# A change to a kernel

A Trainium2 kernel in raw Bass. Each change is traced through the code before it is run; then its result is given, and at the end why.

## The inputs

From the reference program:

~~~python
D_MODEL = 1024
BATCH = 1
SEQ = 1024
DEPTH = 1
MEM_LEN = 256
EPS = 1e-6
CONV_WIDTH = 3
A_WIDTH = D_MODEL // 2
HEAD_DIM = 64
ATTN_WIDTH = D_MODEL // 2
N_Q_HEADS = ATTN_WIDTH // HEAD_DIM
N_KV_HEADS = N_Q_HEADS // 4
KV_WIDTH = N_KV_HEADS * HEAD_DIM
WINDOW = 128
BLOCK = 128
ROPE_THETA = 500000.0
ROT_DIM = HEAD_DIM // 4
MEM_HEADS = 4
MEM_HEAD_DIM = D_MODEL // 8
MEM_WIDTH = MEM_HEADS * MEM_HEAD_DIM
N_BRANCHES = 3
IN_SIZES = (A_WIDTH, A_WIDTH, A_WIDTH, A_WIDTH,
            ATTN_WIDTH, KV_WIDTH, KV_WIDTH, ATTN_WIDTH,
            MEM_WIDTH, MEM_WIDTH,
            N_BRANCHES * D_MODEL)
IN_WIDTH = sum(IN_SIZES)
kernel_name = "hybrid_gated_conv_swa_memxattn_block"
_drawn_inputs = setup_inputs
def setup_inputs(seed: int = 0) -> dict:
    key = jax.random.key(seed)
    ks = jax.random.split(key, 14)
    f32 = jnp.float32
    nrm = lambda k, shape, fan_in: jax.random.normal(k, shape, f32) * (fan_in ** -0.5)
    gain = lambda k, shape: 1.0 + 0.05 * jax.random.normal(k, shape, f32)
    return {
        "x": jax.random.normal(ks[0], (BATCH, SEQ, D_MODEL), f32),
        "mem": jax.random.normal(ks[1], (BATCH, MEM_LEN, D_MODEL), f32),
        "g_pre": gain(ks[2], (DEPTH, D_MODEL)),
        "w_in": nrm(ks[3], (DEPTH, D_MODEL, IN_WIDTH), D_MODEL),
        "w_conv": nrm(ks[4], (DEPTH, CONV_WIDTH, A_WIDTH), CONV_WIDTH),
        "attn_sink": 0.5 * jax.random.normal(ks[5], (DEPTH, N_Q_HEADS), f32),
        "g_mem": gain(ks[6], (DEPTH, D_MODEL)),
        "w_mem_kv": nrm(ks[7], (DEPTH, D_MODEL, 2 * MEM_WIDTH), D_MODEL),
        "w_up_a": nrm(ks[8], (DEPTH, A_WIDTH, D_MODEL), A_WIDTH),
        "w_up_b": nrm(ks[9], (DEPTH, ATTN_WIDTH, D_MODEL), ATTN_WIDTH),
        "w_up_m": nrm(ks[10], (DEPTH, MEM_WIDTH, D_MODEL), MEM_WIDTH),
        "w_out": nrm(ks[11], (DEPTH, D_MODEL, D_MODEL), D_MODEL),
        "g_post": gain(ks[12], (DEPTH, D_MODEL)),
    }
def setup_inputs(seed=0):
    import zlib
    import numpy as np
    out = dict(_drawn_inputs(seed))
    spreads = {}
    factors = {'attn_sink': 64.0, 'g_mem': 8.0, 'w_up_b': 5.012}
    for name, (base, spread) in spreads.items():
        noise = np.random.default_rng([zlib.crc32(name.encode()), seed]).standard_normal(out[name].shape)
        drawn = base * np.exp(spread * noise) if base else spread * noise
        out[name] = __import__('jax').numpy.asarray(drawn.astype(out[name].dtype))
    for name, factor in factors.items():
        out[name] = (out[name] * factor).astype(out[name].dtype)
    return out
~~~

## The kernel

This version passes the check below. Parts that the changes do not touch are left out, as marked.

~~~python
from contextlib import ExitStack
import numpy as np
import concourse.bass as bass
from concourse import mybir
P = 128
D = 1024
SEQ = 1024
KC = D // P
NB = SEQ // P
HALF = 512
AW = D // 2
AC = AW // P
HEAD = 64
GROUP = 4
HEADS = 8
MEM = 256
MHEADS = 4
# ... lines 18 to 20 left out
ROT = HEAD // 4
BANKS = (2, 0, 1)
HC = KC // 2
# ... lines 24 to 35 left out
PAIRS = len(TILES)
P_DIRECT, P_SPILL, P_ATT, P_CONV = 3, 3, 4, PAIRS - 2 * AC
SILU = (3, 4, 3 + AC // 2 + KC, 4 + AC // 2 + KC)
P_LAST = PAIRS - 1
ATT_GROUPS = 2 * NB
M_STEPS = 16
B11, T3, T2, T4, B21, T1, B22 = range(7)
H_OF = {"P1": B11, "P2": B21, "P3": B22, "P4": T4, "P5": T1, "P6": T2, "P7": T3}
A11, A12, A21, A22, S1, S2, S4 = range(7)
# ... lines 45 to 59 left out
NS = len(ORDER)
N_DIRECT = 4 * P_DIRECT
PRODUCTS = [slot for slot in ORDER[N_DIRECT:] if slot[0] != "m"]
BANK_AT = {slot: n for n, slot in enumerate(PRODUCTS)}
SPLITS = (T3, T2, T4, T1)
RING = 4
# ... lines 66 to 72 stand in the diff
MX0, MNH0, MNL0, MSQ0, MST0, MK0, MV0 = 0, 2048, 4096, 8192, 12288, 6144, 8192
# ... lines 74 to 76 left out
YA_ORDER = (2, 0, 1, 3)
# ... lines 78 to 85 left out
H_BLOCKS = [(idx, j, at + j * HALF) for idx, at in ((B11, B11F), (B21, B21F), (B12, B12F), (B22, B22F))
            for j in range(HC)]
# ... lines 88 to 93 stand in the diff
    def __init__(self, eng, sem):
        self.eng, self.sem, self.count = eng, sem, 0
    def link(self, ins):
        self.count += 1
        ins.then_inc(self.sem, 1)
        self.eng.wait_ge(self.sem, self.count)
def at_least(eng, sem, count):
    if count > 0:
        eng.wait_ge(sem, count)
def hybrid_layer(nc, x, mem, w8, wup, wmem, wout, g_pre, g_mem, g_post, w_conv, sink,
                 cos, sin, mask, ident_in, out):
    ctx = ExitStack()
    with ctx:
# ... lines 107 to 110 left out
        def sem(name):
            return ctx.enter_context(nc.semaphore(name))
# ... lines 113 to 121 left out
        spots = sb("spots", [P, 7, HALF])
        snaps = sb("snaps", [P, 3, HALF])
# ... lines 124 to 127 left out
        wconv = sb("wconv", [P, 3, AC])
# ... lines 129 to 136 left out
        def f32(at, width):
            return area[:, at:at + width]
# ... lines 139 to 146 left out
        pt_lo = f32r(PTL0, 3 * HALF).rearrange("p (j n) -> p j n", j=3)
# ... lines 148 to 155 stand in the diff
        mn_hi = f32r(MNH0, KC * MEM).rearrange("p (k m) -> p k m", k=KC)
        mn_lo = f32r(MNL0, KC * MEM).rearrange("p (k m) -> p k m", k=KC)
        m_spots = f32(MST0, 4 * HALF).rearrange("p (n w) -> p n w", n=4)
        mk_hi = f32r(MK0, MHEADS * MEM).rearrange("p (h m) -> p h m", h=MHEADS)
        mk_lo = f32r(MK0 + MHEADS * MEM, MHEADS * MEM).rearrange("p (h m) -> p h m", h=MHEADS)
# ... lines 161 to 168 left out
        conv_cu, conv_t, conv_sig = f32(CU0, SEQ + 2), f32(CT0, SEQ), f32(CSIG0, SEQ)
# ... lines 170 to 178 left out
        wo_of = [wo_tiles(hc, B21), wo_tiles(hc, T2)]
        mb = hc[:, B22, :, :, :].rearrange("p n k s -> p (n k s)").rearrange("p (b n k q) -> p b n k q", b=2, n=2, k=KC)
# ... lines 181 to 184 left out
        sa = psum("sa", [P, 3, HALF])
        pv = psum("pv", [P, HALF])
        spare = [sa[:, 0, :], sa[:, 1, :], sa[:, 2, :], pv[:, :]]
        tile_banks = [pm[:, 0, :], pm[:, 1, :], sa[:, 0:2, :].rearrange("p n s -> p (n s)")]
# ... lines 189 to 195 stand in the diff
            n = BANK_AT[(p, name)] % 4
# ... lines 197 to 204 left out
            return f32(SIG0 + n % 2 * HALF, HALF)
# ... lines 206 to 220 stand in the diff
        s_made, hi_made, lo_made, slot_done = sem("s_made"), sem("hi_made"), sem("lo_made"), sem("slot_done")
        a_made, b_made, c_made, d_made = sem("a_made"), sem("b_made"), sem("c_made"), sem("d_made")
        c11, c12, c21, c22 = sem("c11"), sem("c12"), sem("c21"), sem("c22")
# ... lines 224 to 232 left out
        mem_turned, mn_made, mk_hi_made, mk_lo_made, mv_made = (sem("mem_turned"), sem("mn_made"), sem("mk_hi_made"),
                                                                sem("mk_lo_made"), sem("mv_made"))
# ... lines 235 to 239 left out
        cz_sig, ya_made, ya_hi_made, ya_lo_made = sem("cz_sig"), sem("ya_made"), sem("ya_hi_made"), sem("ya_lo_made")
# ... lines 241 to 245 left out
        wo_hi_made, wo_lo_made = sem("wo_hi_made"), sem("wo_lo_made")
        up_half_done, out_half_done, out_done = sem("up_half_done"), sem("out_half_done"), sem("out_done")
        mb_hi_made, mb_lo_made = sem("mb_hi_made"), sem("mb_lo_made")
# ... lines 249 to 279 left out
        def _(sp):
            def load_spot(j, p):
                if 0 < p <= P_DIRECT:
                    sp.wait_ge(lo_made, AT[(p - 1, DIRECT[j])] + 1)
                elif p > P_DIRECT:
                    last = {A11: "P1", A12: "P2", A21: "P7", A22: "P4"}[j]
                    sp.wait_ge(lo_made, AT[(p - 1, last)] + 1)
                    sp.wait_ge(s_made, 4 * (p - 1 - P_DIRECT) + {A11: 3, A12: 4, A21: 3, A22: 1}[j])
                if p == PAIRS:
                    src = wup[j]
# ... lines 290 to 303 stand in the diff
                for g in range(2):
                    own, other = slice(g * HEAD, (g + 1) * HEAD), slice((1 - g) * HEAD, (2 - g) * HEAD)
                    if c is None:
                        sp.dma_start(kh_d[own, g, :], rope_hi_f32[own, :]).then_inc(k_stored, 16)
                        sp.dma_start(kh_d[other, g, :], rope_hi_f32[own, :]).then_inc(k_stored, 16)
                    else:
                        sp.dma_start(q_d[:, own, g, c, :].rearrange("b p q -> p b q"),
                                     rope_hi_f32[own, :].rearrange("p (b q) -> p b q", b=NB)).then_inc(q_stored, 16)
                        sp.dma_start(q_d[:, other, g, c, :].rearrange("b p q -> p b q"),
                                     rope_lo_f32[own, :].rearrange("p (b q) -> p b q", b=NB)).then_inc(q_stored, 16)
                if c is None:
                    sp.dma_start(kl_d, rope_lo_f32).then_inc(k_stored, 16)
# ... lines 316 to 325 left out
            for dst, src in ((gmem[:, :], g_mem), (wconv[:, :, :], w_conv), (sinkb[:, :], sink), (maskb[:, :], mask)):
                sp.dma_start(dst, src).then_inc(small_landed, 16)
            for j in (A11, A21, A12, A22):
                load_spot(j, 1)
# ... lines 330 to 352 stand in the diff
                else:
# ... lines 354 to 367 left out
            def load_sb(i):
                if i == 0:
                    for j in range(4):
                        sp.wait_ge(raw_stored[j], 16 * 2)
                else:
                    sp.wait_ge(yb_made, i)
                sp.dma_start(s_b.rearrange("p (c q) -> p c q", c=AC),
                             raw_d[T_ZB - T_GA:T_ZB - T_GA + AC, :, i * P:(i + 1) * P].rearrange("c p q -> p c q")
                             ).then_inc(sb_landed, 16)
# ... lines 377 to 408 left out
            def store_block(p, step):
# ... lines 410 to 422 stand in the diff
                    if name + 4 < M_STEPS:
# ... lines 424 to 427 left out
                    continue
# ... lines 429 to 435 stand in the diff
                        for n in range(4):
                            load_m(n)
                elif name == "P2":
# ... lines 439 to 446 stand in the diff
                        store_cross(i - 1)
# ... lines 448 to 453 stand in the diff
                        load_block((gr + 1) // 2)
                    if gr == ATT_GROUPS - 1:
# ... lines 456 to 461 stand in the diff
                store_block(p, name)
            store_cross(NB - 1)
            sp.wait_ge(ob_stored, 16 * NB)
            def load_gate(g):
                if g < 2:
                    sp.wait_ge(mpv_done, NB)
# ... lines 468 to 522 left out
        def _(pool):
            def low_part(n):
                pool.wait_ge(hi_made, n + 1)
                nc.gpsimd.tensor_tensor(ring[:, n % RING, 1, :], operand(n), ring[:, n % RING, 0, :].bitcast(F32),
                                        ALU.subtract).then_inc(lo_made, 1)
# ... lines 528 to 538 left out
            def rope_low(j):
                pool.wait_ge(rope_hi, j + 1)
                nc.gpsimd.tensor_tensor(rope_lo_r, rotated(j), rope_hi_f32, ALU.subtract).then_inc(rope_lo, 1)
# ... lines 542 to 546 left out
            low_part(3)
            for n in range(4, 2 * KC, 2):
# ... lines 549 to 556 stand in the diff
                low_of_combination(T3, j)
            low_part(8)
            for j in (0, 2):
# ... lines 560 to 572 stand in the diff
            for j in (0, 2):
                low_of_combination(T1, j)
# ... lines 575 to 589 left out
        def _(pe):
# ... lines 591 to 611 left out
            def first_pair():
                for n in range(2 * KC):
# ... lines 614 to 620 left out
                    for side in range(2):
# ... lines 622 to 626 left out
                        mm = direct(0, name, half, kk % HC, tile_bank(side), kk == 0, kk == KC - 1)
                        if half == 1 and kk % HC == HC - 1:
                            mm.then_inc(slot_done, 1)
            def direct_pair(p):
                for side in range(2):
                    t = 2 * p + side
# ... lines 633 to 639 stand in the diff
                        pe.wait_ge(hi_made, n + 1)
                        pe.wait_ge(lo_made, n + 1)
                        for half in range(2):
                            for k in range(HC):
                                mm = direct(p, name, half, k, tile_bank(t), c == 0 and k == 0, c == 1 and k == HC - 1)
                        mm.then_inc(slot_done, 1)
            def strassen(p, name):
                n, idx = AT[(p, name)], H_OF[name]
                at = BANK_AT[(p, name)]
                if at >= 4:
                    before, earlier = PRODUCTS[at - 4]
                    pe.wait_ge({"P1": a_made, "P2": c11, "P6": b_made, "P7": c_made, "P4": c21, "P5": d_made,
# ... lines 652 to 658 stand in the diff
                    pe.wait_ge(comb_pool, 2 * (SPLITS.index(idx) + 1))
                    pe.wait_ge(comb_dve, 2 * (SPLITS.index(idx) + 1))
                product(n, lambda k: hc[:, idx, 0, k, :], lambda k: hc[:, idx, 1, k, :],
                        bank_of(p, name)).then_inc(slot_done, 1)
            def turn_x(n, pairs=(0, 1)):
                half, k = divmod(n, KC)
                for b in [2 * pair + b for pair in pairs for b in range(2)]:
                    if half and b % 2 == 0:
                        pe.wait_ge(xs_made, 3 + b // 2)
                    at = X0 + (4 * half + b) * D + k * P
# ... lines 669 to 677 left out
            def scores(gr):
# ... lines 679 to 683 left out
                for h in range(GROUP):
# ... lines 685 to 687 left out
# ... lines 688 to 694 stand in the diff
                    pe.matmul(sa[:, b, 0:WIN], q_stack[:, g, h, :], kwin_lo[:, g, :],
                              start=False, stop=True).then_inc(scored, 1)
            def turn_probs(gr):
                pe.wait_ge(p_ready, gr + 1)
                for j, bank in enumerate(BANKS):
                    for h in range(GROUP):
                        mm = pe.transpose(sa[:, bank, h * P:(h + 1) * P], probs[:, h, j * P:(j + 1) * P], ident[:, :])
# ... lines 702 to 714 left out
            def turn_mem(n):
# ... lines 716 to 720 left out
                for kk in range(2):
                    for b in range(2):
                        k = 2 * n + kk
                        mm = pe.transpose(sa[:, n % 3, kk * MEM + b * P:kk * MEM + (b + 1) * P],
                                          memx[:, b, k * P:(k + 1) * P], ident[:, :])
                mm.then_inc(mem_turned, 1)
            def mem_step(i):
# ... lines 728 to 731 left out
                if i < 8:
# ... lines 733 to 741 stand in the diff
                        pe.matmul(bank, hi, mn_hi[:, kk, :], start=(kk == 0), stop=False)
                        pe.matmul(bank, hi, mn_lo[:, kk, :], start=False, stop=False)
                        mm = pe.matmul(bank, lo, mn_hi[:, kk, :], start=False, stop=(kk == KC - 1))
                else:
# ... lines 746 to 751 stand in the diff
                        at = slice(b * P, (b + 1) * P)
                        pe.matmul(bank, mn_hi[:, k, at], hi, start=(k == 0), stop=False)
                        pe.matmul(bank, mn_hi[:, k, at], lo, start=False, stop=False)
                        mm = pe.matmul(bank, mn_lo[:, k, at], hi, start=False, stop=(k == KC - 1))
                mm.then_inc(slot_done, 1)
# ... lines 757 to 861 left out
            for g in range(2):
                up(g, YA_ORDER[3:], False, False, True).then_inc(slot_done, 1)
            for g in range(2, UPS):
                up(g, (0, 1, 2, 3), True, True, True).then_inc(slot_done, 1)
            def out_block(b):
                p = b % 2
                if b < 2:
# ... lines 869 to 887 stand in the diff
                out_block(b)
        @block.scalar
        def _(act):
            def high_part(n):
                wait_operand(act, n)
                at_least(act, slot_done, n - RING + 1)
                nc.scalar.activation(ring[:, n % RING, 0, :], operand(n), ACT.Copy).then_inc(hi_made, 1)
            def take_a(p):
# ... lines 896 to 902 stand in the diff
# ... lines 903 to 909 left out
            def high_of_h(n):
                idx, j, _ = H_BLOCKS[n]
                act.wait_ge(x_turned, n + 1)
                nc.scalar.activation(hc[:, idx, 0, j, :], spare[n % 4], ACT.Identity,
                                     scale=gpre[:, n % KC:n % KC + 1]).then_inc(h_hi_made, 1)
            def high_of_combination(idx):
                if idx == T1:
                    wait_slot(act, 2, "A21")
                for j in range(HC):
# ... lines 919 to 931 stand in the diff
# ... lines 932 to 955 left out
            def rope_high(j):
                act.wait_ge(roped, j + 1)
                if j == 0:
                    act.wait_ge(comb_hi, 2 * HC)
                else:
# ... lines 961 to 992 stand in the diff
                at_least(act, silu_made, n - 1)
                if n == 0:
                    act.wait_ge(comb_pool, 2 * len(SPLITS))
                    act.wait_ge(comb_dve, 2 * len(SPLITS))
                side, half = ((0, 0), (1, 0), (1, 1), (0, 1))[nth]
                nc.scalar.activation(sig_block(n), raw_block(side, half), ACT.Sigmoid).then_inc(sig_made, 1)
# ... lines 999 to 1039 left out
            def ya_high(nth):
# ... lines 1041 to 1043 left out
                nc.scalar.activation(y_of[0][:, nth, 0, :], src, ACT.Copy).then_inc(ya_hi_made, 1)
            for n, (p, name) in list(enumerate(ORDER))[N_DIRECT:]:
                if name == "P1":
                    take_a(p)
                high_part(n + RING)
# ... lines 1049 to 1055 stand in the diff
                        nc.scalar.copy(mv[:, 0, :], sa[:, 2, :])
                        nc.scalar.copy(mv[:, 1, :], pv[:, :]).then_inc(mv_made, 1)
                    continue
                gr, i = p - P_ATT, p - P_CONV
                if name == "P1":
# ... lines 1061 to 1067 stand in the diff
                        ya_high(0)
                        ya_high(1)
# ... lines 1070 to 1083 stand in the diff
                    if p == P_CONV - 2:
                        mem_squares()
# ... lines 1086 to 1093 stand in the diff
                        act.wait_ge(mem_var, 1)
# ... lines 1095 to 1101 stand in the diff
                act.wait_ge(gate_landed[g % 2], 16 * (g // 2 + 1))
                nc.scalar.activation(gate[:, g % 2, :], gate[:, g % 2, :], ACT.Sigmoid).then_inc(gate_sig, 1)
            def y_high(n):
                which, c = divmod(n, AC)
                act.wait_ge(y_landed[n % 4], 16 * (n // 4 + 1))
                if n == AC:
                    act.wait_ge(slot_done, NS + KC)
# ... lines 1109 to 1152 left out
        def _(dve):
# ... lines 1154 to 1206 left out
                                            hc[:, idx, 0, j, :].bitcast(F32), ALU.subtract).then_inc(comb_dve, 1)
# ... lines 1208 to 1216 stand in the diff
                nc.vector.tensor_tensor(spots[:, A21, :], spots[:, A11, :], spots[:, A21, :],
                                        ALU.subtract).then_inc(s_made, 1)
            def sum_s2(p):
                dve.wait_ge(s_made, 4 * (p - P_DIRECT) + 1)
                if p > P_DIRECT:
                    dve.wait_ge(lo_made, AT[(p - 1, "P6")] + 1)
# ... lines 1223 to 1238 left out
                nc.vector.tensor_tensor(raw_block(0, 0), bank_of(p, "P2"), sum_of(p), ALU.add).then_inc(c11, 1)
# ... lines 1240 to 1242 left out
                nc.vector.tensor_tensor(sum_of(p), bank_of(p, "P6"), sum_of(p), ALU.add).then_inc(b_made, 1)
# ... lines 1244 to 1247 left out
                nc.vector.tensor_tensor(snaps[:, 2, :], bank_of(p, "P7"), sum_of(p), ALU.add).then_inc(c_made, 1)
# ... lines 1249 to 1257 left out
                nc.vector.tensor_tensor(raw_block(1, 0), bank_of(p, "P4"), snaps[:, 2, :], ALU.add).then_inc(c21, 1)
# ... lines 1259 to 1261 left out
                nc.vector.tensor_tensor(raw_block(1, 1), bank_of(p, "P5"), snaps[:, 2, :], ALU.add).then_inc(c22, 1)
                nc.vector.tensor_tensor(sum_of(p), bank_of(p, "P5"), sum_of(p), ALU.add).then_inc(d_made, 1)
            def take_c12(p):
# ... lines 1265 to 1268 left out
                nc.vector.tensor_tensor(raw_block(0, 1), bank_of(p, "P3"), sum_of(p), ALU.add).then_inc(c12, 1)
            def times_sigmoid(p, nth):
                side, half = ((0, 0), (1, 0), (1, 1), (0, 1))[nth]
                n = silu_block(p, nth)
# ... lines 1273 to 1288 stand in the diff
            nc.vector.memset(st[:, :, :], 0.0).then_inc(st_cleared, 1)
# ... lines 1290 to 1292 left out
            for n in range(2 * KC):
# ... lines 1294 to 1296 left out
                if n == 5:
# ... lines 1298 to 1325 stand in the diff
                dve.wait_ge(comb_pool, 2 * len(SPLITS))
                for half in range(2):
                    dve.wait_ge(v_turned, half + 1)
                    bank = (sa[:, 2, :], pv[:, :])[half].rearrange("p (b d) -> p b d", b=4)
# ... lines 1330 to 1333 left out
                    for g in range(2):
                        ins = nc.vector.tensor_tensor(v_pair[:, blocks, g, cols[1 - g]], bank[:, :, cols[g]],
                                                      v_pair[:, blocks, g, cols[g]].bitcast(F32), ALU.subtract)
                    ins.then_inc(v_made, 1)
            def clear_keys():
                dve.wait_ge(q_stored, 16 * 16)
                dve.wait_ge(k_stored, 16 * 5)
                nc.vector.memset(kwin_lo_f32[HEAD:P, 0, :], 0.0)
                nc.vector.memset(kwin_lo_f32[0:HEAD, 1, :], 0.0).then_inc(kz_made, 1)
# ... lines 1343 to 1386 left out
            def split_mem(n):
                dve.wait_ge(mem_turned, n + 1)
                for kk in range(2):
                    k, part = 2 * n + kk, sa[:, n % 3, kk * MEM:(kk + 1) * MEM]
                    link(nc.vector.tensor_scalar(mn_hi[:, k, :], part, gmem[:, k:k + 1], None, ALU.mult))
                    ins = nc.vector.scalar_tensor_tensor(out=mn_lo[:, k, :], in0=part, scalar=gmem[:, k:k + 1],
# ... lines 1393 to 1395 left out
            def stage_mq(i):
                dve.wait_ge(mq_landed, 16 * (i + 1))
                at_least(dve, mscored, 2 * i)
                link(nc.vector.tensor_copy(mq_hi, mq_raw))
                nc.vector.tensor_tensor(mq_lo, mq_raw, mq_hi.bitcast(F32), ALU.subtract).then_inc(mq_staged, 1)
# ... lines 1401 to 1413 left out
            def cross_take(i):
                dve.wait_ge(mturned, 2 * i + 2)
                at_least(dve, mpv_done, i)
                nc.vector.tensor_copy(mprobs_t[:, 1, :], sa[:, 1, :]).then_inc(mpt_dve, 1)
            def take_cross(i):
                dve.wait_ge(mpv_done, i + 1)
# ... lines 1420 to 1434 stand in the diff
            def conv_b(p):
                dve.wait_ge(c12, p - P_DIRECT + 1)
                link(nc.vector.tensor_tensor(conv_t, conv_t, raw_tile(0), ALU.mult))
            def conv_y(p):
# ... lines 1439 to 1441 left out
                dst = f32(YA0 + c * SEQ, SEQ) if c < 2 else conv_t
                nc.vector.tensor_tensor(dst, conv_t, conv_sig, ALU.mult).then_inc(ya_made, 1)
            def ya_low(nth):
                c = YA_ORDER[nth]
                dve.wait_ge(ya_hi_made, nth + 1)
                src = f32(YA0 + c * SEQ, SEQ) if c < 2 else conv_t
                nc.vector.tensor_tensor(y_of[0][:, nth, 1, :], src, y_of[0][:, nth, 0, :].bitcast(F32),
                                        ALU.subtract).then_inc(ya_lo_made, 1)
            for p, name in ORDER[N_DIRECT:]:
                if p == "m":
# ... lines 1452 to 1458 stand in the diff
                        nc.vector.memset(conv_cu[:, 0:1], 0.0)
                        link(nc.vector.memset(conv_cu[:, SEQ + 1:SEQ + 2], 0.0))
                        stage_mq(0)
                    continue
                gr, i = p - P_ATT, p - P_CONV
                if name == "P1":
# ... lines 1465 to 1489 stand in the diff
                        cross_max(i)
                    if p == P_CONV - 1:
# ... lines 1492 to 1505 stand in the diff
                        split_mem(2)
                    if 0 <= gr < ATT_GROUPS:
# ... lines 1508 to 1522 stand in the diff
                        dve.wait_ge(mem_ssq, 2)
                        nc.vector.tensor_scalar(st[:, 8, 0:2], st[:, 7, 0:2], 1.0 / D, EPS, ALU.mult,
                                                ALU.add).then_inc(mem_var, 1)
                        dve.wait_ge(mem_var, 1)
                    if 0 <= gr < ATT_GROUPS:
# ... lines 1528 to 1543 stand in the diff
            take_cross(NB - 1)
            def wo_low(n):
                nh, k = divmod(n, KC)
                dve.wait_ge(wo_hi_made, n + 1)
                nc.vector.tensor_tensor(wo_of[nh][:, k, 1, :], spots[:, 4 + n % 3, :],
                                        wo_of[nh][:, k, 0, :].bitcast(F32), ALU.subtract).then_inc(wo_lo_made, 1)
# ... lines 1550 to 1568 left out
            def last_gate_up(half):
# ... lines 1570 to 1580 left out
                ins = nc.vector.tensor_tensor(merged[:, KC - 1, cols], merged[:, KC - 1, cols], gated, ALU.add)
# ... lines 1582 to 1630 left out
    half = ROT // 2
# ... lines 1632 to 1634 left out
    for row in (0, HEAD):
# ... lines 1636 to 1643 left out
def kernel(x, mem, g_pre, w_in, w_conv, attn_sink, g_mem, w_mem_kv, w_up_a, w_up_b, w_up_m, w_out, g_post):
# ... lines 1645 to 1677 left out
    ins = [nc.dram_tensor(f"in_{n}", a.shape, F32, kind="ExternalInput").ap() for n, a in arrays.items()]
# ... lines 1679 to 1682 left out
~~~

## The check

Each version is built for the chip and then run in the instruction-level simulator with its race detector on. The run must end, and the outputs must be finite and agree with the reference within bounds. A version can fail by a data race, a semaphore race, a deadlock, NaN or inf, wrong values, a read of memory that it has not written, or a refusal by the build. The simulator fills memory that was never written with NaN and refuses most reads of bytes that still belong to an earlier tile.

## Change 1, to the kernel above

~~~diff
--- before.py
+++ after.py
@@ -66,7 +66,7 @@
 UPS = 3 * KC
 AREA = 14400
 X0, B11F, B21F, B12F, B22F, T3F = 0, 8192, 10240, 12288, 0, 2048
-COS0, SIN0, SWAP0, RAW0, QHI0, QLO0, ROT0, VR0, VP0 = 4096, 5120, 6144, 7168, 0, 1024, 2048, 3072, 12288
+COS0, SIN0, SWAP0, ROT1, QHI0, QLO0, ROT0, VR0, VP0 = 4096, 5120, 6144, 7168, 0, 1024, 2048, 3072, 12288
 QS0, KWH0, KWL0, PR0, PTH0, PTL0, OS0, OO0 = 0, 1024, 1792, 2560, 4096, 5632, 7168, 7680
 O0 = 10240
 SIG0, SB0 = 8192, 9728
@@ -88,6 +88,8 @@
 SUM_AT = {T1: B11F, T3: T3F, T2: B12F, T4: B21F}
 ROPES = [(0, None), (1, 0), (2, 1), (3, 2), (5, 3)]
 V_TILE = 4
+TILE_SLOTS = (3, 4, 6, 8, 10, 12)
+SWAP_ROWS = [(r + ROT // 2) % ROT if r < ROT else r for r in range(HEAD // 2)]
 def silu_block(p, nth):
     return 4 * SILU.index(p) + nth
 class Chain:
@@ -148,8 +150,7 @@
         o_side = f32(OS0, HALF)
         o_out = f32(OO0, HALF)
         v_pair = f32r(VP0, NB * 2 * P).rearrange("p (b g d) -> p b g d", b=NB, g=2)
-        cosb, sinb, swap, rope_raw, v_raw = (f32(at, SEQ) for at in (COS0, SIN0, SWAP0, RAW0, VR0))
-        early_rot = [snaps[:, 0:2, :].rearrange("p n s -> p (n s)"), spots[:, S1:S1 + 2, :].rearrange("p n s -> p (n s)")]
+        cosb, sinb, swap, v_raw = (f32(at, SEQ) for at in (COS0, SIN0, SWAP0, VR0))
         rope_hi_r, rope_lo_r = f32r(QHI0, SEQ), f32r(QLO0, SEQ)
         rope_hi_f32, rope_lo_f32 = rope_hi_r.bitcast(F32), rope_lo_r.bitcast(F32)
         memx = f32(MX0, 2 * D).rearrange("p (b d) -> p b d", b=2)
@@ -189,7 +190,9 @@
         def tile_bank(t):
             return tile_banks[t % 3]
         def rotated(j):
-            return early_rot[j] if j < 2 else f32(ROT0, SEQ)
+            if j == 1:
+                return snaps[:, 0:2, :].rearrange("p n s -> p (n s)")
+            return f32(ROT0 if j == 3 else ROT1, SEQ)
         def y_block(n):
             return f32(Y0 + n % 4 * SEQ, SEQ)
         def bank_of(p, name):
@@ -206,15 +209,14 @@
         x_landed = [sem(f"x_landed{b}") for b in range(NB)]
         ident_landed, small_landed = sem("ident_landed"), sem("small_landed")
         spot_landed = [sem(f"spot_landed{j}") for j in range(4)]
-        rope_landed, swap_cleared, swapped, roped = (sem("rope_landed"), sem("swap_cleared"), sem("swapped"),
-                                                     sem("roped"))
+        rope_landed, swapped, roped = sem("rope_landed"), sem("swapped"), sem("roped")
         rope_hi, rope_lo, q_stored, k_stored = sem("rope_hi"), sem("rope_lo"), sem("q_stored"), sem("k_stored")
         st_cleared, ssq_made, var_made, root_made, xs_made = (sem("st_cleared"), sem("ssq_made"), sem("var_made"),
                                                               sem("root_made"), sem("xs_made"))
         x_turned, h_copied, comb_hi = sem("x_turned"), sem("h_copied"), sem("comb_hi")
         h_hi_made, h_lo_pool, h_lo_dve = sem("h_hi_made"), sem("h_lo_pool"), sem("h_lo_dve")
         comb_pool, comb_dve = sem("comb_pool"), sem("comb_dve")
-        raw_made, cos_made, v_copied = sem("raw_made"), sem("cos_made"), sem("v_copied")
+        cos_made, v_copied = sem("cos_made"), sem("v_copied")
         sig_made, silu_made = sem("sig_made"), sem("silu_made")
         sb_landed, yb_made, sm_landed = sem("sb_landed"), sem("yb_made"), sem("sm_landed")
         sum_made = {T3: sem("t3_made"), T2: sem("t2_made"), T4: sem("t4_made"), T1: sem("t1_made")}
@@ -290,14 +292,6 @@
                 else:
                     src = w8[TILES[p][j // 2]][:, (j % 2) * HALF:(j % 2 + 1) * HALF]
                 sp.dma_start(spots[:, j, :], src).then_inc(spot_landed[j], 16)
-            def swap_rows(j):
-                sp.wait_ge(raw_made, j + 1)
-                sp.wait_ge(swap_cleared, 1)
-                at_least(sp, roped, j)
-                half_rot = ROT // 2
-                for row in (0, HEAD):
-                    sp.dma_start(swap[row:row + half_rot, :], rope_raw[row + half_rot:row + ROT, :]).then_inc(swapped, 16)
-                    sp.dma_start(swap[row + half_rot:row + ROT, :], rope_raw[row:row + half_rot, :]).then_inc(swapped, 16)
             def store_rope(j):
                 c = ROPES[j][1]
                 sp.wait_ge(rope_lo, j + 1)
@@ -330,23 +324,16 @@
             sp.wait_ge(x_turned, 2 * KC)
             sp.dma_start(cosb, cos).then_inc(rope_landed, 16)
             sp.dma_start(sinb, sin).then_inc(rope_landed, 16)
-            load_spot(A11, 2)
-            load_spot(A12, 2)
-            swap_rows(0)
-            load_spot(A21, 2)
-            swap_rows(1)
-            load_spot(A22, 2)
+            for j in range(4):
+                load_spot(j, 2)
             store_rope(0)
             load_spot(A11, 3)
             load_spot(A12, 3)
-            swap_rows(2)
             store_rope(1)
             load_spot(A21, 3)
             load_spot(A22, 3)
-            swap_rows(3)
             store_rope(2)
             store_rope(3)
-            swap_rows(4)
             def store_raw(p, side, half, made):
                 if p in SILU:
                     sp.wait_ge(silu_made, silu_block(p, {(0, 0): 0, (1, 0): 1, (1, 1): 2, (0, 1): 3}[side, half]) + 1)
@@ -410,13 +397,13 @@
                 if not P_SPILL <= p < P_CONV:
                     return
                 late = p in SILU
-                if step == ("P7" if late else "P2"):
+                if step == ("P5" if late else "P2"):
                     store_raw(p, 0, 0, c11)
-                elif step == ("P3" if late else "P4"):
+                elif step == ("next P2" if late else "P4"):
                     store_raw(p, 1, 0, c21)
-                elif step == ("next P1" if late else "P5"):
+                elif step == ("next P6" if late else "P5"):
                     store_raw(p, 1, 1, c22)
-                elif step == ("next P2" if late else "P3"):
+                elif step == ("next P7" if late else "P3"):
                     store_raw(p, 0, 1, c12)
             for p, name in ORDER[N_DIRECT:]:
                 if p == "m":
@@ -429,7 +416,6 @@
                 gr, i = p - P_ATT, p - P_CONV
                 if name == "P1":
                     load_spot(A11, p + 1)
-                    store_block(p - 1, "next P1")
                     if p == P_ATT:
                         load_block(0)
                     if p == P_ATT + ATT_GROUPS:
@@ -439,8 +425,6 @@
                     load_spot(A12, p + 1)
                     load_spot(A21, p + 1)
                     store_block(p - 1, "next P2")
-                    if p == P_DIRECT:
-                        store_rope(4)
                     if 1 <= gr <= ATT_GROUPS and gr % 2 == 0:
                         store_attention(gr // 2 - 1)
                     if p > P_CONV:
@@ -448,6 +432,9 @@
                         load_sm(i)
                 elif name == "P6":
                     load_spot(A22, p + 1)
+                    store_block(p - 1, "next P6")
+                    if p == P_DIRECT:
+                        store_rope(4)
                     if 1 <= gr < ATT_GROUPS and gr % 2 == 1:
                         load_sb(gr // 2)
                     if 0 <= gr < ATT_GROUPS - 1 and gr % 2 == 1:
@@ -456,6 +443,8 @@
                         sp.wait_ge(scored, 4 * ATT_GROUPS)
                         for b in range(2):
                             sp.dma_start(memx[:, b, :], mem[b * P:(b + 1) * P, :]).then_inc(mem_landed, 16)
+                elif name == "P7":
+                    store_block(p - 1, "next P7")
                 elif name == "P5":
                     if P_CONV <= p < P_LAST:
                         load_mq(p + 1 - P_CONV)
@@ -549,8 +538,6 @@
                 low_of_h(n)
             low_part(4)
             low_part(5)
-            pool.wait_ge(x_turned, 2 * KC)
-            nc.gpsimd.memset(swap, 0.0).then_inc(swap_cleared, 1)
             low_part(6)
             low_part(7)
             for j in (0, 2):
@@ -560,13 +547,13 @@
                 low_of_combination(T2, j)
             rope_low(0)
             low_part(9)
+            rope_low(1)
+            low_part(10)
             for j in (0, 2):
                 low_of_combination(T4, j)
-            low_part(10)
-            rope_low(1)
             low_part(11)
+            low_part(12)
             rope_low(2)
-            low_part(12)
             low_part(13)
             rope_low(3)
             low_part(14)
@@ -633,7 +620,6 @@
                     if t >= 3:
                         before = [c for c, _ in ROPES].index(t - 3)
                         pe.wait_ge(cos_made, before + 1)
-                        pe.wait_ge(raw_made, before + 1)
                     for c in range(2):
                         name = DIRECT[2 * side + c]
                         n = AT[(p, name)]
@@ -652,7 +638,6 @@
                                 "P3": c12}[earlier], before - P_DIRECT + 1)
                 elif at < 2:
                     pe.wait_ge(cos_made, 4)
-                    pe.wait_ge(raw_made, 4)
                 else:
                     pe.wait_ge(v_copied, 1)
                 if p == P_DIRECT and idx in SPLITS:
@@ -688,7 +673,6 @@
                     elif gr == 0:
                         pe.wait_ge(v_made, 2)
                         pe.wait_ge(cos_made, len(ROPES))
-                        pe.wait_ge(raw_made, len(ROPES))
                     else:
                         pe.wait_ge(pt_lo_made, 3 * (gr - 1) + h + 1)
                     pe.matmul(sa[:, b, 0:WIN], q_stack[:, g, h, :], kwin_hi[:, g, :], start=True, stop=False)
@@ -733,9 +717,9 @@
                     head, u = divmod(i, 2)
                     if i == 0:
                         pe.wait_ge(mn_made, 4)
-                    if u == 0 and head >= 2:
-                        pe.wait_ge(mk_lo_made, head - 1)
-                    bank = sa[:, head % 2, 0:MEM]
+                    if u == 0 and head >= 3:
+                        pe.wait_ge(mk_lo_made, head - 2)
+                    bank = sa[:, head % 3, 0:MEM]
                     for k in range(HC):
                         hi, lo = ring[:, r, 0, k * P:(k + 1) * P], ring[:, r, 1, k * P:(k + 1) * P]
                         kk = HC * u + k
@@ -746,6 +730,7 @@
                     k = i - 8
                     if k == 0:
                         pe.wait_ge(o_taken, ATT_GROUPS)
+                        pe.wait_ge(mk_lo_made, 3)
                     for b in range(2):
                         bank = (sa[:, 2, :], pv[:, :])[b]
                         hi, lo = ring[:, r, 0, :], ring[:, r, 1, :]
@@ -869,19 +854,24 @@
                     pe.wait_ge(up_taken, UPS - (0 if p else 1))
                 else:
                     pe.wait_ge(out_drained[p], b // 2)
-                pe.wait_ge(mb_hi_made, b + 2)
-                pe.wait_ge(mb_lo_made, b + 2)
-                for half in range(2):
+                steps = [(half, k) for half in range(2) for k in range(KC)]
+                if b == 0:
+                    steps.sort(key=lambda step: step[1] == KC - 1)
+                for half, k in steps:
                     dst = pm[:, p, half * HALF:(half + 1) * HALF]
-                    for k in range(KC):
-                        if b == 0:
-                            pe.wait_ge(wo_lo_made, half * KC + k + 1)
-                        hi, lo = mb[:, p, 0, k, :], mb[:, p, 1, k, :]
-                        wo = wo_of[half]
-                        pe.matmul(dst, hi, wo[:, k, 0, :], start=(k == 0), stop=False)
-                        pe.matmul(dst, lo, wo[:, k, 0, :], start=False, stop=False)
-                        mm = pe.matmul(dst, hi, wo[:, k, 1, :], start=False, stop=(k == KC - 1))
-                    if half == 0 and b == NB - 1:
+                    if b == 0:
+                        pe.wait_ge(wo_lo_made, half * KC + k + 1)
+                        pe.wait_ge(mb_hi_made, 1 + (k == KC - 1))
+                        pe.wait_ge(mb_lo_made, 1 + (k == KC - 1))
+                    elif (half, k) == steps[0]:
+                        pe.wait_ge(mb_hi_made, b + 2)
+                        pe.wait_ge(mb_lo_made, b + 2)
+                    hi, lo = mb[:, p, 0, k, :], mb[:, p, 1, k, :]
+                    wo = wo_of[half]
+                    pe.matmul(dst, hi, wo[:, k, 0, :], start=(k == 0), stop=False)
+                    pe.matmul(dst, lo, wo[:, k, 0, :], start=False, stop=False)
+                    mm = pe.matmul(dst, hi, wo[:, k, 1, :], start=False, stop=(k == KC - 1))
+                    if b == NB - 1 and (half, k) == (0, KC - 1):
                         mm.then_inc(out_half_done, 1)
                 mm.then_inc(out_done, 1)
             for b in range(NB):
@@ -896,7 +886,7 @@
                 wait_slot(act, p, "P1")
                 at_least(act, c12, p - P_DIRECT - 1)
                 if p == P_DIRECT:
-                    act.wait_ge(rope_lo, 4)
+                    act.wait_ge(rope_lo, 2)
                 nc.scalar.copy(sum_of(p), bank_of(p, "P1")).then_inc(a_made, 1)
             def square_sum(b):
                 act.wait_ge(x_landed[b], 16)
@@ -919,13 +909,6 @@
                     act.wait_ge(sum_made[idx], j + 1)
                     nc.scalar.activation(hc[:, idx, 0, j, :], f32(SUM_AT[idx] + j * HALF, HALF),
                                          ACT.Copy).then_inc(comb_hi, 1)
-            def take_raw(j):
-                t = ROPES[j][0]
-                act.wait_ge(slot_done, (3, 4, 6, 8, None, 12)[t])
-                at_least(act, swapped, 64 * j)
-                if j == 0:
-                    act.wait_ge(x_turned, 2 * KC)
-                nc.scalar.copy(rope_raw, tile_bank(t)).then_inc(raw_made, 1)
             act.wait_ge(st_cleared, 1)
             nc.scalar.activation(st[:, 11, 0:1], st[:, 10, 0:1], ACT.Sqrt)
             for b in range(4):
@@ -961,32 +944,27 @@
                     act.wait_ge(k_stored, 16 * 5)
                     at_least(act, q_stored, 16 * 4 * (j - 1))
                 nc.scalar.activation(rope_hi_r, rotated(j), ACT.Copy).then_inc(rope_hi, 1)
-            take_raw(0)
             high_part(6)
             high_part(7)
             act.wait_ge(ssq_made, NB)
             high_of_combination(T3)
-            take_raw(1)
             high_part(8)
             high_of_combination(T2)
             rope_high(0)
             high_part(9)
+            rope_high(1)
+            high_part(10)
             high_of_combination(T4)
-            take_raw(2)
-            high_part(10)
-            rope_high(1)
             high_part(11)
-            take_raw(3)
+            high_part(12)
             rope_high(2)
-            high_part(12)
             high_part(13)
             wait_slot(act, 2, "A12")
             nc.scalar.copy(v_raw, tile_bank(V_TILE)).then_inc(v_copied, 1)
             rope_high(3)
+            high_of_combination(T1)
             high_part(14)
-            high_of_combination(T1)
             high_part(15)
-            take_raw(4)
             def block_sigmoid(p, nth, made):
                 n = silu_block(p, nth)
                 act.wait_ge(made, p - P_DIRECT + 1)
@@ -1049,7 +1027,7 @@
                 if p == "m":
                     if name < 8 and name % 2 == 1:
                         act.wait_ge(slot_done, n + 1)
-                        nc.scalar.activation(mk_hi[:, name // 2, :], sa[:, (name // 2) % 2, 0:MEM],
+                        nc.scalar.activation(mk_hi[:, name // 2, :], sa[:, (name // 2) % 3, 0:MEM],
                                              ACT.Copy).then_inc(mk_hi_made, 1)
                     if name == M_STEPS - 1:
                         act.wait_ge(slot_done, n + 1)
@@ -1061,7 +1039,7 @@
                     if 1 <= gr <= ATT_GROUPS:
                         side(gr - 1)
                     if p - 1 in SILU:
-                        block_sigmoid(p - 1, 3, c12)
+                        block_sigmoid(p - 1, 2, c22)
                     if 2 <= i and i % 2 == 0:
                         conv_sigmoid(i // 2 - 1)
                     if p == P_LAST:
@@ -1070,14 +1048,16 @@
                 elif name == "P2":
                     if p == P_DIRECT:
                         rope_high(4)
+                    if p - 1 in SILU:
+                        block_sigmoid(p - 1, 3, c12)
                 elif name == "P6":
-                    if p in SILU:
-                        block_sigmoid(p, 0, c11)
                     if 0 <= gr < ATT_GROUPS:
                         exps(gr)
                     if 0 <= i:
                         cross_exps(i)
                 elif name == "P7":
+                    if p in SILU:
+                        block_sigmoid(p, 0, c11)
                     if p == P_LAST:
                         ya_high(2)
                 elif name == "P4":
@@ -1086,8 +1066,6 @@
                 elif name == "P5":
                     if 0 <= gr < ATT_GROUPS:
                         take_probs(gr)
-                    if p in SILU:
-                        block_sigmoid(p, 1, c21)
                     if 0 <= i:
                         cross_take(i)
                     if p == P_CONV - 2:
@@ -1095,7 +1073,7 @@
                         nc.scalar.activation(st[:, 2, 0:2], st[:, 8, 0:2], ACT.Sqrt).then_inc(mem_root, 1)
                 elif name == "P3":
                     if p in SILU:
-                        block_sigmoid(p, 2, c22)
+                        block_sigmoid(p, 1, c21)
             conv_sigmoid(AC - 1)
             ya_high(3)
             def gate_sigmoid(g):
@@ -1208,9 +1186,7 @@
             def sums_first(p):
                 for j in (A11, A21, A22):
                     dve.wait_ge(spot_landed[j], 16 * (p + 1))
-                if p == P_DIRECT:
-                    dve.wait_ge(rope_lo, 2)
-                else:
+                if p > P_DIRECT:
                     dve.wait_ge(lo_made, AT[(p - 1, "P5")] + 1)
                 nc.vector.tensor_tensor(spots[:, S1, :], spots[:, A21, :], spots[:, A22, :], ALU.add).then_inc(s_made, 1)
                 dve.wait_ge(s_made, 4 * (p - P_DIRECT) + 1)
@@ -1273,16 +1249,21 @@
                 dve.wait_ge(sig_made, n + 1)
                 part = raw_block(side, half)
                 nc.vector.tensor_tensor(part, part, sig_block(n), ALU.mult).then_inc(silu_made, 1)
+            def swap_rows(j):
+                t = ROPES[j][0]
+                dve.wait_ge(slot_done, TILE_SLOTS[t])
+                at_least(dve, roped, j)
+                nc.vector.stream_shuffle(swap, tile_bank(t), SWAP_ROWS).then_inc(swapped, 1)
             def times_cos(j):
                 t = ROPES[j][0]
                 dve.wait_ge(rope_landed, 32)
-                dve.wait_ge(raw_made, j + 1)
                 if j >= 2:
-                    dve.wait_ge(rope_lo, j)
+                    dve.wait_ge(rope_lo, j - 1)
+                if j == 3:
                     dve.wait_ge(comb_pool, 2)
                 nc.vector.tensor_tensor(rotated(j), tile_bank(t), cosb, ALU.mult).then_inc(cos_made, 1)
             def rotate(j):
-                dve.wait_ge(swapped, 64 * (j + 1))
+                dve.wait_ge(swapped, j + 1)
                 link(nc.vector.tensor_tensor(swap, swap, sinb, ALU.mult))
                 dve.wait_ge(cos_made, j + 1)
                 nc.vector.tensor_tensor(rotated(j), rotated(j), swap, ALU.add).then_inc(roped, 1)
@@ -1298,28 +1279,34 @@
                     scale_pair(3)
                 if n >= KC + HC:
                     sum_t1(n - KC - HC)
+            swap_rows(0)
             times_cos(0)
             for j in range(HC):
                 sum_t3(j)
             for j in range(HC):
                 sum_t2(j)
             rotate(0)
+            swap_rows(1)
             times_cos(1)
             low_of_combination(T3)
+            rotate(1)
             for j in range(HC):
                 sum_t4(j)
-            rotate(1)
+            swap_rows(2)
+            times_cos(2)
             low_of_combination(T2)
-            times_cos(2)
+            rotate(2)
             low_of_combination(T4)
-            rotate(2)
+            swap_rows(3)
             times_cos(3)
+            rotate(3)
             sums_first(P_DIRECT)
             sum_s2(P_DIRECT)
             sum_s4(P_DIRECT)
-            rotate(3)
             low_of_combination(T1)
+            swap_rows(4)
             times_cos(4)
+            rotate(4)
             dve.wait_ge(small_landed, 64)
             def make_values():
                 cols = [slice(g * HEAD, (g + 1) * HEAD) for g in range(2)]
@@ -1420,15 +1407,17 @@
                 at_least(dve, om_stored, 16 * i)
                 dve.wait_ge(sm_landed, 16 * (i + 1))
                 nc.vector.tensor_tensor(mo_out, pv[:, :], s_m, ALU.mult).then_inc(om_taken, 1)
-            def conv_taps(p):
-                c = (p - P_CONV) // 2
+            def conv_product(p):
                 dve.wait_ge(c12, p - P_DIRECT + 1)
                 link(nc.vector.tensor_tensor(conv_cu[:, 1:SEQ + 1], raw_tile(0), raw_tile(1), ALU.mult))
-                if c == AC - 1:
-                    dve.wait_ge(ya_hi_made, 1)
-                    dve.wait_ge(ya_lo_made, 1)
-                link(nc.vector.tensor_scalar(conv_t, conv_cu[:, 0:SEQ], wconv[:, 0, c:c + 1], None, ALU.mult))
-                for tap in (1, 2):
+            def conv_tap(p, tap):
+                c = (p - P_CONV) // 2
+                if tap == 0:
+                    if c == AC - 1:
+                        dve.wait_ge(ya_hi_made, 1)
+                        dve.wait_ge(ya_lo_made, 1)
+                    link(nc.vector.tensor_scalar(conv_t, conv_cu[:, 0:SEQ], wconv[:, 0, c:c + 1], None, ALU.mult))
+                else:
                     link(nc.vector.scalar_tensor_tensor(out=conv_t, in0=conv_cu[:, tap:tap + SEQ],
                                                         scalar=wconv[:, tap, c:c + 1], in1=conv_t,
                                                         op0=ALU.mult, op1=ALU.add))
@@ -1452,7 +1441,7 @@
                     if name < 8 and name % 2 == 1:
                         nth = name // 2
                         dve.wait_ge(mk_hi_made, nth + 1)
-                        nc.vector.tensor_tensor(mk_lo[:, nth, :], sa[:, nth % 2, 0:MEM], mk_hi[:, nth, :].bitcast(F32),
+                        nc.vector.tensor_tensor(mk_lo[:, nth, :], sa[:, nth % 3, 0:MEM], mk_hi[:, nth, :].bitcast(F32),
                                                 ALU.subtract).then_inc(mk_lo_made, 1)
                     if name == M_STEPS - 1:
                         dve.wait_ge(slot_done, AT[("m", name)] + 1)
@@ -1465,25 +1454,19 @@
                     if 1 <= gr <= ATT_GROUPS:
                         take_output(gr - 1)
                     if p - 1 in SILU:
-                        times_sigmoid(p - 1, 2)
-                    if p == P_ATT:
-                        clear_keys()
-                    if 1 <= i:
-                        stage_mq(i)
+                        times_sigmoid(p - 1, 1)
                     if 2 <= i and i % 2 == 0:
                         conv_b(p - 1)
                     if p == P_LAST:
                         ya_low(0)
-                        conv_taps(p - 1)
-                        ya_low(1)
+                    if 1 <= i and i % 2:
+                        conv_tap(p - 1, 0)
                 elif name == "P2":
                     take_c11(p)
-                    if p - 1 in SILU:
-                        times_sigmoid(p - 1, 3)
-                    if p == P_DIRECT:
-                        rotate(4)
                     if 0 <= gr < ATT_GROUPS:
                         softmax_head(gr)
+                    if p - 1 in SILU:
+                        times_sigmoid(p - 1, 2)
                     if 1 <= i:
                         take_cross(i - 1)
                     if 0 <= i:
@@ -1492,14 +1475,16 @@
                         split_mem(0)
                 elif name == "P6":
                     add_p6(p)
+                    if p - 1 in SILU:
+                        times_sigmoid(p - 1, 3)
                     if p == P_CONV - 1:
                         split_mem(1)
                     if 2 <= i and i % 2 == 0:
                         conv_y(p - 1)
+                    if p == P_LAST:
+                        ya_low(1)
                 elif name == "P7":
                     add_p7(p)
-                    if p in SILU:
-                        times_sigmoid(p, 0)
                     if p == P_SPILL:
                         make_values()
                     if p == P_CONV - 1:
@@ -1508,15 +1493,19 @@
                         softmax_tail(gr)
                     if 0 <= i:
                         cross_norm(i)
-                    if p == P_LAST:
-                        ya_low(2)
+                    if 1 <= i and i % 2:
+                        conv_tap(p - 1, 1)
                 elif name == "P4":
                     take_c21(p)
                     if p < P_LAST:
                         sums_first(p + 1)
                         sum_s2(p + 1)
+                    if p in SILU:
+                        times_sigmoid(p, 0)
                     if p == P_CONV - 1:
                         split_mem(3)
+                    if p == P_LAST:
+                        ya_low(2)
                 elif name == "P5":
                     take_c22(p)
                     if p == P_CONV - 2:
@@ -1528,16 +1517,20 @@
                         take_probs(gr)
                     if 0 <= i:
                         cross_take(i)
+                    if 1 <= i and i % 2:
+                        conv_tap(p - 1, 2)
                 elif name == "P3":
                     take_c12(p)
-                    if p in SILU:
-                        times_sigmoid(p, 1)
                     if p < P_LAST:
                         sum_s4(p + 1)
+                    if p == P_DIRECT:
+                        clear_keys()
                     if p == P_CONV - 2:
                         scale_mem()
-                    if 0 <= i < NB - 2 and i % 2 == 0:
-                        conv_taps(p)
+                    if 0 <= i < NB - 1:
+                        stage_mq(i + 1)
+                    if 0 <= i and i % 2 == 0:
+                        conv_product(p)
             conv_b(P_LAST)
             conv_y(P_LAST)
             ya_low(3)
~~~

### Trace

1. The diff, in order.
   - `RAW0` becomes `ROT1` (7168). `TILE_SLOTS` and `SWAP_ROWS` are new. `rope_raw` and `early_rot` go; `rotated(j)` is snaps for 1, `ROT0` for 3, `ROT1` for 0, 2, 4.
   - Semaphores `swap_cleared` and `raw_made` go.
   - SP: the `swap_rows` DMAs go. Late stores move to P5 / next P2 / next P6 / next P7. `store_rope(4)` moves to P6.
   - Pool: the memset of `swap` goes; `low_part` and `rope_low` calls are reordered.
   - PE: `raw_made` waits go; key products of mem use `head % 3`; `out_block` reorders its steps for b = 0.
   - ACT: `take_a` waits for `rope_lo` 2; `take_raw` goes; sigmoids move one or two slots later.
   - DVE: `sums_first` loses a wait; `stream_shuffle` does the swap; `times_cos` waits change; the loop's sigmoid products, `clear_keys`, `stage_mq` and conv steps move.

2. Swap. `nc.vector.stream_shuffle(swap, tile_bank(t), SWAP_ROWS)`: the list has 32 entries, rows 0..7 and 8..15 exchanged, the rest kept. The Trainium skill describes the shuffle as a 32-way permute, so each quadrant gets the same one. Rows 32..47 and 96..111 are now permuted too and rows 16..31 are no longer zero; the result depends on `sinb` being zero there. The host lines that fill sin are left out, though `for row in (0, HEAD)` fits that. All 128 rows of `swap` are written, so no unwritten byte is multiplied.

3. Does the shuffle overwrite x (area 6144..7168) too early? It waits for `slot_done` 3. In `first_pair` that increment is for half 1, kk = 7, after the last transposes on PE, and matmuls complete in order. That closes it.

4. Bank reuse without `raw_made`: `swap_rows(j)` comes before `times_cos(j)` on DVE, so `cos_made` j+1 covers both reads. PE tile 3 waits for `cos_made` 1, tile 4 for 2, tile 5 for 3, P1 for 4. ACT no longer reads these banks. Closed.

5. `ROT1` reuse: `times_cos(2)` waits for `rope_lo` 1, the last read of `rotated(0)`. `times_cos(4)` waits for `rope_lo` 3, the last read of `rotated(2)`. j = 3 writes 2048..3072 after `comb_pool` 2. `swap` reuse: `at_least(dve, roped, j)`. `take_a(3)` writes snaps after `rope_lo` 2, which ends `rotated(1)`. All ordered.

6. Prologue cycle? ACT `rope_high(1)` needs `k_stored` 80, from `store_rope(0)`, which needs `rope_lo` 1; before it SP needs at most `lo_made` 8. Pool gives `low_part(7)`, T3, 8, T2, then `rope_low(0)`. `rope_high(2)` needs `q_stored` 64 from `store_rope(1)`, whose earlier spot loads need `lo_made` 10; pool gives 9 before `rope_low(1)`. `rope_high(3)` needs `store_rope(2)`, behind `lo_made` 12, given by `low_part(11)` before `rope_low(2)`. `high_part(14)` needs DVE sums, which stand before DVE's T1. No cycle.

7. `clear_keys` at P3 of p = 3 needs `q_stored` 256, so `store_rope(4)` at SP's P6 of p = 3. Nothing ahead of that on SP waits for DVE's P3. Closed.

8. Sigmoid chain, p in SILU = (3, 4, 13, 14). ACT: nth 0 at P7, 1 at P3, 2 at next P1, 3 at next P2. DVE: nth 0 at P4, 1 at next P1, 2 at next P2, 3 at next P6. n rises by one on both engines, and `silu_made >= n - 1` is met each time (n = 3 needs 2, given at next P1). No cycle between these two engines.

9. Late stores on SP: (0,0) at P5, (1,0) at next P2, (1,1) at next P6, (0,1) at next P7. Block (0,1) waits for `silu_made` of nth 3, from DVE's next P6. DVE rewrites (0,1) only at P3 of the next p, so the buffer has room. Does any instruction on SP itself need these stores sooner?

10. It does. `load_sb(0)`: `if i == 0: for j in range(4): sp.wait_ge(raw_stored[j], 16 * 2)`. It is called in SP's P6 branch: `if 1 <= gr < ATT_GROUPS and gr % 2 == 1: load_sb(gr // 2)`. With `gr = p - P_ATT` and P_ATT = 4, the first trip is p = 5, gr = 1.
    Each of the four semaphores belongs to one block and must reach 32. Stores begin at P_SPILL = 3, so two stores per block are p = 3 and p = 4, the two pairs holding the four ZB tiles that are read.
    Count for block (0,1): p = 3 is stored at SP's P7 of p = 4, giving 16. p = 4 is late, so it is stored by `store_block(4, "next P7")`, in SP's P7 branch of p = 5. The loop order is P1, P2, P6, P7, P4, P5, P3, as the bank and sum chain (b_made at P6, then c_made at P7) shows. At P6 of p = 5, SP has issued (0,0) and (1,0) of p = 4, and (1,1) just before by "next P6"; (0,1) is still ahead in its own program.
    The body of `store_raw` is partly left out, but the 16 * 2 with two SILU pairs fits one DMA of 16 per store. In the old placement (0,1) went out at "next P2" of p = 5, before this wait.

11. Can another engine raise `raw_stored` for (0,1)? The stores are SP's, all reached through `store_block`. So SP waits for an instruction behind the wait, on every schedule. ACT and DVE then starve: spot loads for p = 7 on, `raw_stored` waits and the attention loads stop.

12. Remaining places. Mem: head 3 reuses bank 0 after `mk_lo_made` 1; k = 0 waits for `mk_lo_made` 3 before bank `sa[:, 2]`, which head 2 used. ACT and DVE index `% 3` as well. `out_block(0)` places k = 7 of both halves last, each half still starting at k = 0 in its own bank and stopping at k = 7. `conv_product` at P3 precedes the taps at the next P1, P7, P5, and `conv_b` and `conv_y` follow; the DVE order holds.

13. Weighing: every rope and bank change closes on a printed wait. The store of block (0,1) of p = 4 placed after `load_sb(0)` on the same queue is certain and is met at p = 5, early in the attention phase. The forecast is a hang, SP stuck on `raw_stored` at 16 of 32.

Verdict before the run: it deadlocks (chance of passing: 4 in 100).

### Result

The version deadlocked.

~~~text
DeadlockException: Deadlock detected!
simulate(): machine quiescent with 18 timeline(s) still parked — deadlock:
  core 0 I-1043: parked on SemWait { wait: SyncWait { sync_type: semaphore, id: 146, ant_name: Some("hi_made"), wait_mode: sem_ge_imm, wait_value: Some(40), wait_reg: None }, receive_overhead_ns: 35 }
  core 0 I-183: parked on SemWait { wait: SyncWait { sync_type: semaphore, id: 158, ant_name: Some("raw_stored1"), wait_mode: sem_ge_imm, wait_value: Some(32), wait_reg: None }, receive_overhead_ns: 0 }
  core 0 I-2348: parked on SemWait { wait: SyncWait { sync_type: semaphore, id: 164, ant_name: Some("q_landed"), wait_mode: sem_ge_imm, wait_value: Some(32), wait_reg: None }, receive_overhead_ns: 12 }
[cut]
~~~

## Trying a fix

Step 10 found this fault. I-183 waits for `raw_stored1` to reach 32, the wait of `load_sb(0)`. Block (0,1) of p = 4 is stored only by `"next P7"`, behind that wait on SP. The load has to follow this store; q_landed 32 likely starves behind it.

~~~diff
--- before.py
+++ after.py
@@ -436,6 +436,4 @@
                     if p == P_DIRECT:
                         store_rope(4)
-                    if 1 <= gr < ATT_GROUPS and gr % 2 == 1:
-                        load_sb(gr // 2)
                     if 0 <= gr < ATT_GROUPS - 1 and gr % 2 == 1:
                         load_block((gr + 1) // 2)
@@ -446,4 +444,6 @@
                 elif name == "P7":
                     store_block(p - 1, "next P7")
+                    if 1 <= gr < ATT_GROUPS and gr % 2 == 1:
+                        load_sb(gr // 2)
                 elif name == "P5":
                     if P_CONV <= p < P_LAST:
~~~

At P7 of p = 5, SP issues the second store of block (0,1) before `load_sb(0)` waits for it. That store needs only sigmoid products from DVE up to P6. The consumer of `s_b` is likely `take_output` of the odd group, at the next P1, so no cycle is expected. `load_block` and the mem loads now precede the load; the left-out waits of `load_block`, and a fault hidden behind the first hang, are the remaining risks. A pass is likely. Chance of passing: 85 in 100.

The patched version passed the check.

The run confirms that `load_sb` placed after the "next P7" store ends the hang; the patched version was not run on a chip. The patch cures the fault and keeps every late store where the change put it. It gives up only the earlier place of the `s_b` load, for all odd groups, though only gr = 1 waits for `raw_stored`. The tie of `raw_stored1` to block (0,1) and the place of the `s_b` consumer rested on left-out lines.

## Why change 1 failed

The deciding rule comes from the code: one engine's program runs its waits in order, so a wait must follow every increment that it counts from that same program. Before the change, the last of those stores went out at "next P2", ahead of the P6 branch. A chip run would hang as well (not run), since the Trainium skill's debugging page names an unsatisfiable semaphore wait as a usual cause of hangs.

The trace in hindsight. The forecast was right, and by the real cause; steps 10 and 11 decided it. Step 1 is false where it says "sigmoids move one or two slots later"; all four move one slot on ACT: P6 to P7, P5 to P3, P3 to next P1, next P1 to next P2. Step 4 is false where it says that ACT no longer reads these banks: `nc.scalar.copy(v_raw, tile_bank(V_TILE))` stays on ACT and reads `tile_banks[1]`, with `v_copied` to mark its end. Step 10 took the slot order and 16 per store from left-out lines; the message and the patched version's pass fit both. That pass settles in the simulator the rope, bank, mem and `out_block` doubts. Step 2's zero rows in `sinb` and step 3's place of the last transposes rested on left-out lines.

To carry over. When a store is moved to a later slot of an issuing engine's program, list every wait on its semaphore in that same program and check that each still comes after the store it counts.
